# A change to a kernel

A Trainium2 kernel in raw Bass. Each change is traced through the code before it is run; then its result is given, and at the end why.

## The inputs

From the reference program:

~~~python
D_MODEL = 1024
BATCH = 1
SEQ = 256
DEPTH = 2
N_META = 16
EPS = 1e-6
GATE_CLAMP = 1.0 - 1e-6
CONV_DIM = D_MODEL // 2
CONV_K = 31
MLA_HEADS = D_MODEL // 128
Q_RANK = D_MODEL // 4
KV_RANK = D_MODEL // 8
NOPE_DIM = 64
ROPE_DIM = 32
V_DIM = 64
QK_DIM = NOPE_DIM + ROPE_DIM
ROPE_BASE = 10000.0
Q_BLOCK = 128
HGRN_HEADS = D_MODEL // 256
HGRN_DK = 128
HGRN_DV = (D_MODEL // 2) // HGRN_HEADS
HGRN_CHUNK = 64
D_FF = 4 * D_MODEL
N_BRANCH = 3
SPLIT_SIZES = (
    2 * CONV_DIM,
    Q_RANK,
    KV_RANK,
    ROPE_DIM,
    HGRN_HEADS * HGRN_DK,
    HGRN_HEADS * HGRN_DK,
    HGRN_HEADS * HGRN_DV,
    HGRN_HEADS * HGRN_DV,
    N_BRANCH * D_MODEL,
)
SPLIT_POINTS = tuple(int(s) for s in np.cumsum(SPLIT_SIZES)[:-1])
N_IN = int(sum(SPLIT_SIZES))
DEEPNORM_ALPHA = (2.0 * DEPTH) ** 0.25
DEEPNORM_BETA = (8.0 * DEPTH) ** -0.25
LN_EPS = 1e-5
N_ATTN_HEADS = 8
REL_BUCKETS = 32
REL_MAX_DIST = 2048
A_HEADS = 8
A_HEAD_DIM = D_MODEL // 16
A_BLOCK = 128
def setup_inputs(seed=0):
    out = dict(first_inputs(seed))
    for name, value in second_inputs(seed + 1).items():
        if name != "x":
            out[name + "_2"] = value
    return out
def setup_inputs(seed=0):
    import zlib
    import numpy as np
    out = dict(_drawn_inputs(seed))
    spreads = {}
    factors = {'conv_ln_b': 4.386,
     'q_a_norm_g': 3.512,
     'q_norm_g': 3.492,
     'k_norm_g': 3.84,
     'rel_bias_2': 4.632,
     'ab_conv_2': 2.825,
     'ab_head_norm_2': 34.105,
     'c_gate_b_2': 8.0,
     'c_cmp_pos_2': 4.663,
     'moe_br_g_2': 7.07,
     'moe_br_e_2': 26.068}
    for name, (base, spread) in spreads.items():
        noise = np.random.default_rng([zlib.crc32(name.encode()), seed]).standard_normal(out[name].shape)
        drawn = base * np.exp(spread * noise) if base else spread * noise
        out[name] = jnp.asarray(drawn.astype(out[name].dtype))
    for name, factor in factors.items():
        out[name] = (out[name] * factor).astype(out[name].dtype)
    return out
~~~

## The kernel

This version passes the check below. Parts that the changes do not touch are left out, as marked.

~~~python
from contextlib import ExitStack
import numpy as np
import concourse.bass as bass
from concourse import mybir
F32 = mybir.dt.float32
F32R = mybir.dt.float32r
I32 = mybir.dt.int32
ALU = mybir.AluOpType
ACT = mybir.ActivationFunctionType
AX = mybir.AxisListType
D = 1024
KT = D // 128
# ... lines 13 to 15 left out
T = SEQ + N_META
TOK1 = [(0, 128), (128, 128), (256, T - 256)]
TP = 288
EPS = 1e-6
CLAMP = 1.0 - 1e-6
CONV_K = 31
HEADS = 8
NOPE, ROPE, QK, VD = 64, 32, 96, 64
# ... lines 24 to 34 left out
GROUP = NEXP // 4
# ... lines 36 to 39 left out
CHUNK = 1024
RING = 4
ROUTED_RING = 6
SPLIT = 4
# ... lines 44 to 58 left out
def weight_stream(i):
# ... lines 60 to 80 left out
        for half in range(2):
# ... lines 82 to 87 left out
    moe = lambda l: experts(i["moe_w_gate_2"][l], i["moe_w_up_2"][l], i["moe_w_down_2"][l])
# ... lines 89 to 109 left out
PARAMS, NPAR = layout(
# ... lines 111 to 119 left out
KEPT = NCONST - 384
# ... lines 121 to 162 left out
def constants():
# ... lines 164 to 178 left out
    half = ROPE // 2
# ... lines 180 to 188 left out
    put("eps", np.tile([EPS, LN_EPS], (128, 1)))
    put("rank", np.tile([4.0, 3.0, 2.0, 1.0], (128, 1)))
    return out
class Lane:
    def __init__(self, eng, step):
        self.eng, self.step, self.count = eng, step, {}
    def __call__(self, ins, sem=None):
        sem = sem or self.step
# ... lines 197 to 201 left out
        self.chunks, self.marks, self.known = [], {}, ()
        self.first, self.routed = {}, {}
        self.slot, self.turn, self.before, self.last = [], [], [], {}
        self.by_pool = []
# ... lines 206 to 212 left out
        before = self.last.get(slot)
# ... lines 214 to 216 left out
        self.last[slot] = n
# ... lines 218 to 223 left out
class Follower:
    def __init__(self, splits, split):
        self.splits, self.split, self.next, self.paused = splits, split, 0, False
        self.ceilings = [splits.first["moe", l, "gate", 0, 0] for l in range(2)] + [len(splits.chunks)]
# ... lines 228 to 233 left out
    def to(self, n):
        while self.next < n:
            self.one()
# ... lines 237 to 251 left out
        assert key not in self.of, key
# ... lines 253 to 269 left out
def build_program(nc, stream, params, consts, x_in, out, scratch):
    n_chunks = stream.shape[0] // 128
    with ExitStack() as ctx:
        def sb(name, *shape, dtype=F32, stack=ctx):
            return stack.enter_context(nc.sbuf_tensor(name, [128, *shape], dtype))
        sems = {}
        def sem(name):
            if name not in sems:
                sems[name] = ctx.enter_context(nc.semaphore(name))
            return sems[name]
# ... lines 280 to 286 left out
        RS = sb("RS", TP)
# ... lines 288 to 293 left out
        size = 212000 // 4 - ((RING + 2 * SPLIT) * CHUNK + 5 * KT * T + 8 * TP + NPAR + KEPT + 16 * 256 + 2 * TP + 264 + 120 + 64)
# ... lines 295 to 335 left out
        used = [0]
        def at_region(*shape):
            n = int(np.prod(shape))
            v = region[:, used[0] : used[0] + n]
            used[0] += n
            assert used[0] <= region.shape[1], (used[0], region.shape)
            if len(shape) == 2:
                return v.rearrange("p (a b) -> p a b", a=shape[0])
            if len(shape) == 3:
                return v.rearrange("p (a b c) -> p a b c", a=shape[0], b=shape[1])
            return v
        HC = at_region(4, T + CONV_K - 1)
        CO = at_region(4, T)
        HB = at_region(4, TP)
        HK = at_region(4, TP)
        HQ = at_region(4, TP)
        HG = at_region(4, T)
        HV = at_region(3, 512)
        HR = RS[:, :T]
        CQ = at_region(2, T)
        CKV = at_region(T)
        MV = HV
        KR = at_region(T)
        work = used[0]
        LV = [at_region(4, TP) for _ in range(5)]
        LV += [SQ[:, 4 * TP * j : 4 * TP * j + 4 * TP].rearrange("p (h t) -> p h t", h=4) for j in range(2)]
        HAT = at_region(3, 4, TP)
        NEAR = at_region(3, 4, SB)
# ... lines 364 to 366 left out
        with ExitStack() as first:
            sb("unused_first", 4 * KT * T, stack=first)
            HN_HI, low = (sb(f"HN_{p}", k, T, dtype=F32R, stack=first) for p, k in (("HI", KT), ("LO", KT - 1)))
            assert (2 * KT - 1) * T <= 16 * 256
            assert used[0] + T <= size
            sb("unused_behind", 16 * 256 - (2 * KT - 1) * T + used[0], stack=first)
            BUCKET = GATES[0][:, 0:2, :].rearrange("p a b -> p (a b)")[:, :384]
            HN_LO = [low[:, k, :] for k in range(KT - 1)] + [sb("HN_LAST", T, dtype=F32R, stack=first)[:, :]]
# ... lines 375 to 380 left out
        used[0] = work
        QH = at_region(HEADS, T)
        KH = at_region(HEADS, T)
        RSQ = at_region(HEADS, T)
        P2 = [at_region(3, T) for _ in range(2)] + [SQ[:, : 3 * T].rearrange("p (i t) -> p i t", i=3)]
        PT2 = [at_region(432) for _ in range(2)]
        OT = CO
        HO = HB
        used[0] = 0
        AQ = at_region(KT, 256)
        AK = at_region(KT, 256)
        AV = at_region(2, 512)
        BV = at_region(2, 512)
        BIN = at_region(8, 259)
        BC = at_region(8, 256)
        SBO = at_region(4, 256)
        YAB = at_region(KT, 256)
        ROWS = SQ[:, :2048].rearrange("p (r t) -> p r t", r=8)
        COLS = at_region(16)
        P = [GATES[1][:, :, :].rearrange("p k t -> p (k t)")[:, 512 * j : 512 * j + 512].rearrange("p (i t) -> p i t", i=2) for j in range(4)]
        P += [MIX[:, :, :].rearrange("p k t -> p (k t)")[:, 512 * j : 512 * j + 512].rearrange("p (i t) -> p i t", i=2) for j in range(2)]
        PT = [at_region(384) for _ in range(4)]
        PAIRS = [GATES[1][:, :, :].rearrange("p k t -> p (k t)")[:, 1024 * j : 1024 * j + 1024] for j in range(2)]
        PAIRS += [MIX[:, :, :].rearrange("p k t -> p (k t)")[:, :1024]]
        PAIRS = [p.rearrange("p (b i t) -> p b i t", b=2, i=2) for p in PAIRS]
        PC = YAB[:, 0, :].rearrange("p (i h n) -> p i h n", i=2, h=HEADS)
        PCS = YAB[:, 1, :48].rearrange("p (a i h) -> p a i h", a=3, i=2)
        PCT = BIN[:, :, :].rearrange("p a b -> p (a b)")[:, : HEADS * 256].rearrange("p (h t) -> p h t", h=HEADS)
        KC = at_region(30)
        VC = at_region(2, 128)
# ... lines 411 to 416 stand in the diff
        def cst(name, lo=0, n=None, rows=128):
            at, w = CONSTS[name]
            return CST[:rows, at + lo : at + lo + (w if n is None else n)]
        def ones(k, m):
            return cst("ones", 0, m, k)
        ident = lambda k: cst("ident", 0, k, k)
# ... lines 423 to 427 left out
        splits = Splits()
        def ring_slot(n):
            s = splits.slot[n]
# ... lines 431 to 434 left out
        def _(pe):
            state = {"n": 0, "held": None, "release": []}
            keys = {}
            def filled(done):
                splits.marks[keys.pop(done.name)] = (len(splits.chunks), state["n"])
            def mm(dst, w, x, start=True, stop=True, done=None):
                if isinstance(w, tuple):
                    mm(dst, w[0], x[0], start, False)
                    mm(dst, w[0], x[1], False, False)
                    mm(dst, w[1], x[0], False, stop, done)
                    return
                ins = nc.tensor.matmul(dst, w, x, start=start, stop=stop, skip_group_check=True)
                if done is not None:
                    ins.then_inc(done, 1)
                    filled(done)
                elif state["release"]:
                    ins.then_inc(state["release"].pop(0), 1)
            def turn(dst, src, k, done=None):
                ins = nc.tensor.transpose(dst, src, ident(k))
                if done is not None:
                    ins.then_inc(done, 1)
                    filled(done)
            def columns(w, lo, n):
                return tuple(p[:, lo : lo + n] for p in w) if isinstance(w, tuple) else w[:, lo : lo + n]
            def chunk(split=False, routed=None, by_pool=False):
                n = state["n"]
                splits.place(routed)
                state["n"] += 1
                state["release"] += [state["held"]] if state["held"] is not None else []
                state["held"] = split_used if split else w_used
                if split:
                    i = len(splits.chunks)
                    splits.chunks.append(n)
                    splits.by_pool.append(by_pool)
                    pe.wait_ge(split_pool if by_pool else split_lo, splits.by_pool.count(by_pool))
                    return W_HI[:, i % SPLIT, :], W_LO[:, i % SPLIT, :]
                pe.wait_ge(arrived[splits.slot[n]], 16 * splits.turn[n])
                return ring_slot(n)
# ... lines 473 to 476 left out
            def project(key, x, n=T, chunks=1, ready=None, by_pool=False):
                dst, done = take(*key)
                for c in range(chunks):
                    w = chunk(isinstance(x(0), tuple), by_pool=by_pool)
                    for k in range(KT):
                        last = c == chunks - 1 and k == KT - 1
# ... lines 483 to 485 left out
            def tokens(key, x, tiles):
                dsts = [take(*key, i) for i in range(len(tiles))]
                for c in range(4):
                    w = chunk(isinstance(x(0, 0, 128), tuple))
                    splits.marks[(*key, "chunks")] = (len(splits.chunks), state["n"])
                    for i, (lo, n) in enumerate(tiles):
                        for k in range(2):
                            last = c == 3 and k == 1
# ... lines 494 to 565 left out
            def branch_out(l, b, c):
                src, name = ((CO, "conv_done"), (HO, "hgrn_done"), (OT, None))[b]
                ready = till(name, 4 * l) if name else lambda k: banks.await_read(pe, ("pv", l, k))
# ... lines 569 to 796 left out
            def mean_part(r, k):
# ... lines 798 to 800 left out
                banks.await_read(pe, ("moe", r // 2, "total", k // 2) if r % 2 else ("y_out", r // 2, k))
# ... lines 802 to 818 left out
                pe.wait_ge(sem("before"), l + 1)
# ... lines 820 to 877 left out
            def wide(l, part, e, c):
# ... lines 879 to 881 left out
                for k in range(2):
                    if (part, e) == ("gate", 0):
                        pe.wait_ge(sem("x_split"), KT * (2 * l + 2) + 2 * c + k + 1)
                    for j in range(4):
                        dst, done = outs[j // 2]
                        last = c == 3 and k == 1
# ... lines 888 to 890 left out
                return banks.tile(("moe", l, "total", q)), banks.filled(("moe", l, "total", q))
# ... lines 892 to 901 left out
            def rows(l, part, e, c):
                s = e // GROUP - 1
                key = ("moe", l, part, e)
                dst, done = again(*key) if c else take(*key, bank=(0, 2)[part == "up"])
                w = expert_chunk(l, part, e, c)
                for k in range(2):
                    at = slice(128 * s, 128 * s + 128)
                    last = c == 3 and k == 1
                    mm(dst[:, :], (XG_HI[:, 2 * c + k, at], XG_LO[:, 2 * c + k, at]), columns(w, 512 * k, 512), c + k == 0, last, done if last else None)
            def rows_turn(l, e):
                banks.await_read(pe, ("moe", l, "up", e))
                dst, done = take("moe", l, "turned", e, bank=2)
                for c in range(4):
                    turn(dst[:, 128 * c : 128 * c + 128], HS[:, 128 * c : 128 * c + 128], 128, done if c == 3 else None)
            def rows_down(l, e, c):
                s, first = e // GROUP - 1, e % GROUP + c == 0
                outs = [take("moe", l, "rows", s, h, bank=1 + 2 * h) if first else again("moe", l, "rows", s, h) for h in range(2)]
                w = expert_chunk(l, "down", e, c)
                if c == 0:
                    banks.await_read(pe, ("moe", l, "turned", e))
                for h, (dst, done) in enumerate(outs):
                    last = e % GROUP == GROUP - 1 and c == 3
                    mm(dst[:, :], (HS_HI[:, c, :], HS_LO[:, c, :]), columns(w, 512 * h, 512), first, last, done if last else None)
            def scatter(l, s):
                for m in range(KT):
                    if m % 4 == 0:
                        banks.await_read(pe, ("moe", l, "rows", s, m // 4))
                    dst, done = total(l, m // 2)
                    for p, tile in enumerate((XG_HI, XG_LO)):
                        mm(dst[:, 256 * (m % 2) : 256 * (m % 2) + 256], slot_rows(tile, s)[:, m, :], DT[:, s, :], False, p == 1 and s == 2,
                           done if p == 1 and s == 2 and m % 2 else None)
            def moe_lead(l):
                splits.marks["moe", l, "start"] = (len(splits.chunks), state["n"])
# ... lines 935 to 947 left out
            def c_in():
# ... lines 949 to 956 left out
                for i in range(2):
                    dst, done = take("c_gate", i)
                    mm(dst[:, :24], ones(1, 128), par("cgbias", 1), True, False)
                    for k in range(KT):
                        mm(dst[:, :24], ht_tok(k, 128 * i, 128), PAR[:, at + 24 * k : at + 24 * k + 24], False, k == 7, done if k == 7 else None)
            def compress(s, c):
                if c == 0:
# ... lines 964 to 978 stand in the diff
                hid = CHID[:, 2 * s + 1, :]
                for g in range(1 + s):
                    dst, done = take("c_cmp", s, g)
                    for j in range(2):
                        wt = w[:, 256 * s + 128 * j : 256 * s + 128 * j + 128]
                        if s == 0:
# ... lines 985 to 987 left out
            def c_windows(h):
# ... lines 989 to 996 left out
            def c_products(h):
                c_windows(h)
# ... lines 999 to 1005 left out
            def c_compressed_turn():
                pe.wait_ge(sem("compressed_probs"), 1)
                for p in range(4):
                    dst, done = take("compressed_turned", p)
                    for h in (2 * p, 2 * p + 1):
                        for i in range(2):
                            at = 256 * (h % 2) + 128 * i
                            turn(dst[:15, at : at + 128], PC[:, i, h, :15], 128, done if (h % 2, i) == (1, 1) else None)
# ... lines 1014 to 1029 left out
            for name, *args in SCHEDULE:
                if name in steps:
                    steps[name](*args)
                splits.marks["step", name, *args] = (len(splits.chunks), state["n"])
            splits.known = frozenset(splits.chunks)
            assert state["n"] == n_chunks, (state["n"], n_chunks)
        def bc(ap, shape):
            return ap.to_broadcast(shape)
# ... lines 1038 to 1042 left out
        def _(act):
            lane = Lane(act, sem("scalar_step"))
            def split(s, n):
                act.wait_ge(arrived[splits.slot[n]], 16 * splits.turn[n])
# ... lines 1047 to 1049 left out
            follow = Follower(splits, split)
            def fn(dst, src, f, sem_=None, **kw):
                lane(nc.scalar.activation(dst, src, f, **kw), sem_)
            def fn_free(dst, src, f, key, **kw):
                nc.scalar.activation(dst, src, f, **kw).then_inc(banks.freed(key), 1)
                banks.await_read(act, key)
                follow(key)
            def wait_bank(*key):
                return banks.await_(act, key)
            def evacuate(key, dst, n=T, f=ACT.Copy, rows=128, **kw):
                fn_free(dst, wait_bank(*key)[:rows, :n], f, key, **kw)
# ... lines 1061 to 1064 left out
            def bounds():
                act.wait_ge(sem("lower_bound_args"), 1)
                fn(ST[:, 8:16], ST[:, 8:16], ACT.Exp, sem("lower_bound_exps"))
# ... lines 1068 to 1075 left out
            def norm(r):
# ... lines 1077 to 1089 left out
                for k in range(KT):
                    act.wait_ge(sem("normed"), KT * r + k + 1)
                    if r % 2:
                        fn(FN_HI[r // 2][:, k, :], HN[:, k, at:], ACT.Copy, sem("norm_high"))
                    else:
                        fn(HN_HI[:, k, :], HN[:, k, :], ACT.Copy, sem("hn_high"))
# ... lines 1096 to 1112 left out
            def mla_in(l):
# ... lines 1114 to 1120 left out
                fn_free(KR[NOPE:QK, :], wait_bank("rope", l)[NOPE:QK, :T], ACT.Copy, ("rope", l))
# ... lines 1122 to 1149 left out
            def hgrn_exps(l, j):
# ... lines 1151 to 1154 left out
                fn(x, x, ACT.Exp, sem("level_exps"))
            def hgrn_far(l):
                rows = lambda src, n: src.rearrange("p (h t) -> p h t", h=4)
                fn_free(HAT[:, 0, :, 128:256], rows(wait_bank("far", l, 0)[:, :], 128), ACT.Copy, ("far", l, 0))
# ... lines 1159 to 1176 left out
            def hgrn_place(l, a):
                banks.await_read(act, ("near", l, a))
                n = 4 if a < 2 else 1
                for r in range(n):
                    lo, at = 128 * a + SB * r, slice(SB * r, SB * r + SB)
                    fn(HAT[at, a, :, lo : lo + SB], NEAR[at, a, :, :], ACT.Copy, sem("near_placed") if r == n - 1 else None)
# ... lines 1183 to 1207 left out
            def turned_key_rows(l):
                act.wait_ge(sem("key_turned"), l + 1)
                fn(KH[NOPE:QK, :, :], bc(MU[NOPE:QK, None, :T], [ROPE, HEADS, T]), ACT.Copy, sem("keys_turned"))
# ... lines 1211 to 1215 left out
            def att_scores(l, h):
                act.wait_ge(sem("att_max"), HEADS * l + h + 1)
                s = 16 * (h % 3)
                for i, (lo, n) in enumerate(TOK1):
                    p = P2[h % 3][:n, i, : lo + n]
                    fn(p, p, ACT.Exp, sem("att_exps"), scale=QUERY_SCALE[:n, i, h : h + 1], bias=SM[:n, s + 4 + i : s + 5 + i], accum_out=SM[:n, s + 8 + i : s + 9 + i])
            def att_turn(l, h):
                src = wait_bank("att_turned", l, h)
                if h >= 2:
                    wait_bank("pv", l, h // 2 - 1)
# ... lines 1226 to 1236 left out
            def ff2(l, half):
                for m in range(KT):
                    wait_bank("ff2", l, half, m)
# ... lines 1240 to 1263 left out
            def gate_rows():
                banks.await_read(act, ("gate_cols",))
                floors = COLS[:, :].rearrange("p (i c) -> p i c", i=2)[:, :, 4:8]
                fn(floors, floors, ACT.Exp, sem("floors"))
# ... lines 1268 to 1270 left out
            def a_scores(h):
                act.wait_ge(sem("a_max"), h + 1)
                s = 32 + 16 * (h % 2)
                for i in range(2):
                    p = P[h % 2][:, i, : 128 * i + 128]
                    fn(p, p, ACT.Exp, sem("a_exps"), bias=SM[:, s + 4 + i : s + 5 + i], accum_out=SM[:, s + 8 + i : s + 9 + i])
# ... lines 1277 to 1285 left out
            def b_scores(h):
# ... lines 1287 to 1289 left out
                for i in range(2):
                    act.wait_ge(sem("b_masked"), 2 * h + i + 1)
                    p = P[2 + h % 2][:, i, : 128 * i + 128]
                    fn(p, p, ACT.Exp, sem("b_exps"), bias=COLS[:, 8 * i + h : 8 * i + h + 1])
# ... lines 1294 to 1319 left out
            def x_high(tiles):
                for k in tiles:
                    fn(X_HI[:, k, :], HT[:, k, :], ACT.Copy, sem("x_hi"))
            def x_tok_high(l, i):
                for h in range(2):
                    fn(XK_HI[:, i, 512 * h : 512 * h + 512], wait_bank("x_tok", l, i, h), ACT.Copy, sem("x_tok_hi"))
            def abreast(l, *step):
                follow.to(min(splits.marks["step", step[0], l, *step[1:]][0] + SPLIT - 1, splits.first["moe", l, "last"] + 1))
            def moe_lead(l):
                first = lambda part, e, c=0: splits.first["moe", l, part, e, c]
                ahead = SPLIT - 1
                follow.to(first("gate", 0) + 2)
                x_tok_high(l, 0)
                follow.to(first("gate", 0) + 3)
                x_tok_high(l, 1)
                follow.to(first("gate", 0) + 5)
                for i in range(2):
                    act.wait_ge(sem("group_max"), l + 1)
                    s = RT[:, 56 + 4 * i : 60 + 4 * i]
                    fn(s, RT[:, 20 * i : 20 * i + 4], ACT.Exp, sem("group_exps"), bias=RT[:, 42 + i : 43 + i], accum_out=RT[:, 44 + i : 45 + i])
                act.wait_ge(sem("top_gap"), l + 1)
                fn(RT[:, 46:48], RT[:, 46:48], ACT.Exp, sem("top_exps"))
                follow.to(first("up", 0) + ahead)
                for q in range(2):
                    evacuate(("moe", l, "gate", 0, q), SGM[:, 2 * q : 2 * q + 2, :], 512, ACT.Silu)
                for k in range(KT):
                    follow.to(first("up" if k < 4 else "gate", k // 4, k % 4) + 1 + ahead)
                    if k == 4:
                        evacuate(("slots", l, 0), DT[:, 0:2, :], 512)
                        src = wait_bank("slots", l, 1)
                        fn(DT[:, 2, :], src[:, :256], ACT.Copy)
                        fn_free(SLOTG[:, :], src[:, 256:268], ACT.Copy, ("slots", l, 1))
# ... lines 1352 to 1358 left out
            def gate_out(l, e):
                for q in range(2):
                    act.wait_ge(sem("hidden"), 2 * (GROUP * l + e - 1) + q + 1)
                    evacuate(("moe", l, "gate", e, q), SGM[:, 2 * q : 2 * q + 2, :], 512, ACT.Silu)
# ... lines 1363 to 1366 left out
            def rows(l, part, e, c):
                if (part, c) == ("gate", 3):
                    abreast(l, "rows", part, e, c)
                    evacuate(("moe", l, "gate", e), SGB[:, :], 512, ACT.Silu)
            def rows_turn(l, e):
                abreast(l, "rows_turn", e)
                fn(HS_HI[:, :, :], wait_bank("moe", l, "turned", e)[:, :].rearrange("p (c n) -> p c n", c=4), ACT.Copy, sem("rows_hi"))
            def rows_down(l, e, c):
                if (e % GROUP, c) == (GROUP - 1, 3):
                    abreast(l, "rows_down", e, c)
                    s = e // GROUP - 1
                    for h in range(2):
                        src = wait_bank("moe", l, "rows", s, h)[:, :].rearrange("p (c n) -> p c n", c=4)
                        fn(slot_rows(XG_HI, s)[:, 4 * h : 4 * h + 4, :], src, ACT.Copy, sem("rows_out_hi"))
            def moe_done(l):
                follow.to(splits.first["moe", l, "last"] + 1)
                follow.ceilings.pop(0)
            def c_in():
                for j in range(4):
                    evacuate(("c_src", j), BIN[:, j, :256], 256)
                for j in range(8):
                    evacuate(("c_q", j), AQ[:, j, :], 256, scale=C_SCALE)
                for j in range(4):
                    evacuate(("c_k", j), AK[:, j, :], 256)
                follow(("c_v", "chunks"))
                for i in range(2):
# ... lines 1393 to 1406 stand in the diff
                        evacuate(("c_cmp", s, g), KC[:, :], 30)
                    else:
                        evacuate(("c_cmp", s, g), VC[:15, g, :], 128, rows=15)
            def c_compressed():
                act.wait_ge(sem("compressed_centered"), 1)
                p = PC[:, :, :, :15]
                fn(p, p, ACT.Exp, sem("compressed_exps"))
            def c_compressed_turn():
                act.wait_ge(sem("blocks"), 2)
# ... lines 1416 to 1420 left out
            def c_windows(h):
                c_exps(h, h + 1, ((0, 1), (0, 2), (1, 1), (1, 2)))
            def c_exps(h, maxima, pieces):
                act.wait_ge(sem("c_max"), maxima)
                s = 64 + 20 * (h % 3)
                for i, b in pieces:
                    p = P[2 * (h % 3) + b - 1][:, i, : 128 * i + 128]
                    c = 2 * b + i
                    fn(p, p, ACT.Exp, sem("c_exps"), bias=SM[:, s + 6 + c : s + 7 + c], accum_out=SM[:, s + 12 + c : s + 13 + c])
# ... lines 1430 to 1433 left out
            def c_values(h):
                fn(X_HI[:, h, :], wait_bank("c_pv", h)[:, :256], ACT.Copy, sem("c_high"))
                follow(("c_pv", h))
            steps = locals()
            for name, *args in SCHEDULE:
                follow.paused = name in ("blocks", "compress", "c_gelu", "c_hidden", "c_blocks", "c_windows", "c_compressed", "c_compressed_norm", "c_compressed_turn")
                if name in steps:
                    steps[name](*args)
                follow(("step", name, *args))
        @block.vector
        def _(dve):
            lane = Lane(dve, sem("vector_step"))
            def split(s, n):
                if splits.by_pool[s]:
                    return
                dve.wait_ge(split_hi, s + 1)
                lane(nc.vector.tensor_tensor(W_LO[:, s % SPLIT, :], ring_slot(n), W_HI[:, s % SPLIT, :].bitcast(F32), ALU.subtract), split_lo)
            follow = Follower(splits, split)
            def tt(dst, a, b, op, done=None):
                lane(nc.vector.tensor_tensor(dst, a, b, op), done)
# ... lines 1454 to 1460 left out
            def wait_bank(*key):
                return banks.await_(dve, key)
            def free(ins, *key):
                ins.then_inc(banks.freed(key), 1)
                banks.await_read(dve, key)
                follow(key)
            def split_tile(hi, lo, x, done):
                lane(nc.vector.tensor_copy(hi, x))
                tt(lo, x, hi.bitcast(F32), ALU.subtract, done)
# ... lines 1470 to 1479 left out
            def bound_args():
# ... lines 1481 to 1489 left out
                tt(ST[:, 12:16], l1, ST[:, 16:20], ALU.subtract, sem("lower_bound_args"))
# ... lines 1491 to 1513 left out
            def weighted(r, k):
                at = first_column(r // 2) if r % 2 else 0
                g = par(f"norm{1 + r % 2}{r // 2}")[:, k : k + 1]
                stt(WEIGHTED[:, k, at:], XT[:, k, at:], g, bc(cst("ones", 0, 1), [128, T - at]), ALU.mult, ALU.mult, sem("weighted"))
            def norm(r):
# ... lines 1519 to 1525 left out
                for k in range(KT):
                    stt(HN[:, k, :], XT[:, k, :], g[:, k : k + 1], RS[:, :T], ALU.mult, ALU.mult, sem("normed"))
                if r % 2:
                    for k in range(KT):
                        at = first_column(r // 2)
                        dve.wait_ge(sem("norm_high"), KT * (r // 2) + k + 1)
                        tt(FN_LO[r // 2][:, k, :], HN[:, k, at:], FN_HI[r // 2][:, k, :].bitcast(F32), ALU.subtract, sem("norm_split"))
                else:
                    for k in range(KT):
                        dve.wait_ge(sem("hn_high"), KT * (r // 2) + k + 1)
                        tt(HN_LO[k], HN[:, k, :], HN_HI[:, k, :].bitcast(F32), ALU.subtract, sem("hn_split"))
                if r == 2:
                    zeros()
            def conv_taps(l):
# ... lines 1540 to 1559 left out
                half = CONV_K // 2 + 1
# ... lines 1561 to 1572 left out
            def conv_norm(l):
                mean(("conv_mean", l), MU[:, :T], T, 512)
                tt(CO[:, :, :], CO[:, :, :], bc(MU[:, None, :T], [128, 4, T]), ALU.subtract, sem("conv_centered"))
            def conv_var(l):
                reciprocal_root(("conv_var", l), CONV_ROOT)
                tt(CO[:, :, :], CO[:, :, :], bc(CONV_ROOT[:, None, :], [128, 4, T]), ALU.mult, sem("conv_scaled"))
# ... lines 1579 to 1607 left out
            def hgrn_spans(l):
                for a in range(2):
                    lane(nc.vector.memset(HAT[:, a, :, 128 * a : 128 * a + 128], 0.0))
                for j, n in enumerate(SPANS):
# ... lines 1612 to 1614 left out
                    tt(to_early, bc(ref, list(early.shape)), early, ALU.subtract, sem("level_args"))
                b, x = (v[:, :, :].rearrange("p h (g x) -> p (h g) x", x=8) for v in (HB, LV[NS - 1]))
                tt(x, b, bc(b[:, :, 4:5], list(b.shape)), ALU.subtract, sem("level_args"))
# ... lines 1618 to 1647 left out
            def mla_norm(l):
                reciprocal_root(("cq_var", l), RS[:, :T])
                for k in range(2):
                    stt(CQ[:, k, :], CQ[:, k, :], par(f"qa{l}")[:, k : k + 1], RS[:, :T], ALU.mult, ALU.mult, sem("latents") if k else None)
# ... lines 1652 to 1658 left out
            def hgrn_values(l):
# ... lines 1660 to 1664 left out
                tt(MU[r, :T], MU[r, :T], RS[r, :T], ALU.add, sem("key_turned"))
# ... lines 1666 to 1726 left out
            def ff2(l, half):
                for m in range(KT):
                    src = wait_bank("ff2", l, half, m)
# ... lines 1730 to 1740 left out
                lane(nc.vector.tensor_tensor_scan(ROWS[:4, 7, :], bc(cst("ones", 0, 1, 4), [4, 256]), ROWS[:4, 6, :], 0.0, ALU.mult, ALU.add))
# ... lines 1742 to 1762 left out
            def masked_max(key, p, src, bias_, acc, first=None):
                if first is not None:
                    wait_bank(*first)
# ... lines 1766 to 1783 left out
            def b_scores(h):
                if h == 0:
                    follow.paused = True
                for i in range(2):
# ... lines 1788 to 1791 left out
                    tt(P[2 + h % 2][:, i, :n], src[:, :n], cst("causal", 256 - 128 * i, n), ALU.add, sem("b_masked"))
# ... lines 1793 to 1810 left out
            def b_mean(g):
# ... lines 1812 to 1814 left out
                tt(y, y, AQ[:, pair, :], ALU.subtract, sem("b_centered"))
# ... lines 1816 to 1839 left out
            def layer_norm(r):
                mean(("ln_mean", r), MU[:, :256], 256, D)
                for k in range(KT):
                    tt(HT[:, k, :], HT[:, k, :], MU[:, :256], ALU.subtract, sem("ln_centered"))
# ... lines 1844 to 1848 left out
                ts(BEF[:, :], cst("causal", 256, 128), 0.0, None, ALU.is_lt, done=sem("before"))
# ... lines 1850 to 1857 left out
            def ln_scale(r, tiles):
                for k in tiles:
                    if r % 2 == 0 and k < KT - 1:
                        dve.wait_ge(sem("router_read"), (KT - 1) * (r // 2) + k + 1)
                    tt(HT[:, k, :], HT[:, k, :], RS[:, :256], ALU.mult, sem("ln_scaled"))
# ... lines 1863 to 1909 left out
            def x_low(l, tiles):
                for k in tiles:
                    dve.wait_ge(sem("x_hi"), KT * l + k + 1)
                    tt(X_LO[:, k, :], HT[:, k, :], X_HI[:, k, :].bitcast(F32), ALU.subtract, sem("x_split"))
# ... lines 1914 to 1919 left out
            def expert_weights(l):
# ... lines 1921 to 1932 left out
                tt(RT[:, 46:48], RT[:, 52:54], RT[:, 50:52], ALU.subtract, sem("top_gap"))
# ... lines 1934 to 1944 left out
            def wide_hidden(l, e, q):
                at = slice(2 * q, 2 * q + 2)
                hi, lo = hidden_parts[e]
                src = wait_bank("moe", l, "up", e, q)[:, :].rearrange("p (j n) -> p j n", j=2)
                banks.await_read(dve, ("moe", l, "gate", e, q))
                free(nc.vector.tensor_tensor(HE[:, at, :], src, SGM[:, at, :], ALU.mult), "moe", l, "up", e, q)
                tt(HE[:, at, :], HE[:, at, :], bc(GB[:, e : e + 1, :], [128, 2, 256]), ALU.mult)
                split_tile(hi[:, at, :], lo[:, at, :], HE[:, at, :], sem("hidden"))
            def rows(l, part, e, c):
                if (part, c) == ("up", 3):
                    abreast(l, "rows", part, e, c)
                    src = wait_bank("moe", l, "up", e)
                    banks.await_read(dve, ("moe", l, "gate", e))
                    g = e - GROUP
                    free(nc.vector.scalar_tensor_tensor(HS[:, :], src[:, :], SLOTG[:, g : g + 1], SGB[:, :], ALU.mult, ALU.mult), "moe", l, "up", e)
            def rows_turn(l, e):
                abreast(l, "rows_turn", e)
                dve.wait_ge(sem("rows_hi"), (NEXP - GROUP) * l + e - GROUP + 1)
                src = wait_bank("moe", l, "turned", e)[:, :].rearrange("p (c n) -> p c n", c=4)
                free(nc.vector.tensor_tensor(HS_LO[:, :, :], src, HS_HI[:, :, :].bitcast(F32), ALU.subtract), "moe", l, "turned", e)
            def rows_down(l, e, c):
                if (e % GROUP, c) == (GROUP - 1, 3):
                    abreast(l, "rows_down", e, c)
                    s = e // GROUP - 1
                    for h in range(2):
                        dve.wait_ge(sem("rows_out_hi"), 6 * l + 2 * s + h + 1)
                        src = wait_bank("moe", l, "rows", s, h)[:, :].rearrange("p (c n) -> p c n", c=4)
                        hi, lo = (slot_rows(tile, s)[:, 4 * h : 4 * h + 4, :] for tile in (XG_HI, XG_LO))
                        free(nc.vector.tensor_tensor(lo, src, hi.bitcast(F32), ALU.subtract), "moe", l, "rows", s, h)
# ... lines 1974 to 1980 left out
            def abreast(l, *step):
                follow.to(min(splits.marks["step", step[0], l, *step[1:]][0] + SPLIT - 1, splits.first["moe", l, "last"] + 1))
            def moe_lead(l):
                first = lambda part, e, c=0: splits.first["moe", l, part, e, c]
                ahead = SPLIT - 1
                x_low(l, range(2))
                follow.to(first("gate", 0) + 1)
                x_low(l, range(2, 4))
                follow.to(first("gate", 0) + 2)
                x_low(l, range(4, KT))
                follow.to(first("gate", 0) + 3)
                x_tok_low(l, 0)
                follow.to(first("gate", 0) + 4)
                x_tok_low(l, 1)
                follow.to(first("gate", 0) + 5)
                expert_weights(l)
                for k in range(KT):
                    if k == 4:
                        follow.to(first("gate", 1) + ahead)
                        banks.await_read(dve, ("gate_rows", l, 1))
                        wide_hidden(l, 0, 0)
                        follow.to(first("gate", 1) + 1 + ahead)
                        wide_hidden(l, 0, 1)
                    follow.to(first("up" if k < 4 else "gate", k // 4, k % 4) + 1 + ahead)
# ... lines 2005 to 2009 left out
            def moe_done(l):
                follow.to(splits.first["moe", l, "last"] + 1)
                for q in range(4):
                    src = wait_bank("moe", l, "total", q)[:, :].rearrange("p (k n) -> p k n", k=2)
                    x = HT[:, 2 * q : 2 * q + 2, :]
                    ins = nc.vector.scalar_tensor_tensor(x, x, ALPHA, src, ALU.mult, ALU.add)
                    free(ins, "moe", l, "total", q)
                follow.ceilings.pop(0)
            def blocks(s):
                for g in range(2):
                    banks.await_read(dve, ("c_src", 2 * s + g))
                pos = par("pos")
                for g in range(2):
# ... lines 2023 to 2034 stand in the diff
            def c_windows(h):
                s = 64 + 20 * (h % 3)
                if h >= 3:
                    wait_bank("c_turned", h - 3, 1)
                for i in range(2):
# ... lines 2040 to 2053 left out
            def c_compressed():
# ... lines 2055 to 2066 left out
                tt(p, p, bc(top[:, :, :, None], [128, 2, HEADS, 15]), ALU.subtract, sem("compressed_centered"))
            def c_compressed_norm():
# ... lines 2069 to 2075 left out
                tt(p, p, bc(f[:, :, :, None], [128, 2, HEADS, 15]), ALU.mult, sem("compressed_probs"))
# ... lines 2077 to 2079 left out
            def c_norm_windows(h):
# ... lines 2081 to 2089 left out
                for i in range(2):
                    n = 128 * i + 128
                    p = PAIRS[h % 3][:, :, i, :n]
                    tt(p, p, bc(SM[:, s + 2 + i : s + 6 : 2][:, :, None], [128, 2, n]), ALU.mult, sem("c_probs") if i else None)
            steps = locals()
            for name, *args in SCHEDULE:
                follow.paused = name in ("blocks", "compress", "c_gelu", "c_hidden", "c_blocks", "c_windows", "c_compressed", "c_compressed_norm", "c_compressed_turn")
                if name in steps:
                    steps[name](*args)
                follow(("step", name, *args))
        @block.gpsimd
        def _(pool):
            lane = Lane(pool, sem("gpsimd_step"))
            def split(s, n):
                if not splits.by_pool[s]:
                    return
                pool.wait_ge(split_hi, s + 1)
                lane(nc.gpsimd.tensor_tensor(W_LO[:, s % SPLIT, :], ring_slot(n), W_HI[:, s % SPLIT, :].bitcast(F32), ALU.subtract), split_pool)
            follow = Follower(splits, split)
# ... lines 2109 to 2114 left out
            def ff1(l, half):
                for m in range(FH * half, FH * half + FH):
                    banks.await_read(pool, ("ff1", l, m))
                    x = F1[l][:, m % 4, :]
                    if m == 0:
                        pool.wait_ge(sem("normed"), KT * (2 * l + 1) + 1)
                        lane(nc.gpsimd.tensor_tensor(x, x, RS[:, first_column(l) : T], ALU.mult))
                    lane(nc.gpsimd.tensor_tensor(x, x, x, ALU.mult), sem("squared"))
            def ab_in():
                banks.await_(pool, ("aq", 0))
                lane(nc.gpsimd.memset(BIN[:, :, 0:3], 0.0), sem("b_padding"))
            steps = locals()
            for name, *args in SCHEDULE:
                if name in steps:
                    steps[name](*args)
                follow(("step", name, *args))
        @block.sync
        def _(sp):
            sp.dma_start(XT[:, :, :], x_in).then_inc(sem("x_loaded"), 16)
            sp.dma_start(CST[:, :], consts[:, :KEPT]).then_inc(sem("loaded"), 16)
            sp.dma_start(BUCKET, consts[:, KEPT:]).then_inc(sem("loaded"), 16)
            sp.dma_start(PAR[:, :], params).then_inc(sem("loaded"), 16)
            def load(n, row):
                sp.dma_start(ring_slot(n), stream[bass.ds(row, 128), :]).then_inc(arrived[splits.slot[n]], 16)
            maker = {n: split_pool if by_pool else split_lo for n, by_pool in zip(splits.chunks, splits.by_pool)}
# ... lines 2140 to 2145 left out
            for n in range(n_chunks):
                if splits.before[n] is not None:
                    sp.wait_ge(*rank[splits.before[n]])
                if n not in splits.routed:
                    load(n, 128 * n)
                    continue
                l, g, c = splits.routed[n]
# ... lines 2153 to 2162 left out
def experts_order(l):
# ... lines 2164 to 2183 left out
    return s + down(3)[2:3] + row("down", NEXP - 1) + down(3)[3:] + [("scatter", l, 2), ("moe_done", l)]
def schedule():
# ... lines 2186 to 2226 left out
    s += [("b_norm_weights", H4 - 1), ("b_mean", 0), ("b_turn", H4 - 1), ("y_chunks",), ("b_var", 0), ("b_root", 0), ("split_a",), ("b_recip", 0)]
    s += [("b_values", H4 - 1), ("b_mean", 1), ("b_scale", 0), ("b_var", 1), ("b_root", 1), ("b_recip", 1), ("b_scale", 1)]
    for l in range(2):
        if l:
            press = lambda s_, *at: [("compress", s_, c) for c in at]
            s += [("split_x", 1), ("c_in",), ("blocks", 0), ("blocks", 1), ("c_windows", 0), ("c_windows", 1)] + press(0, 0, 1, 2)
# ... lines 2233 to 2239 stand in the diff
                s += ([("c_turn_windows", h)] if h >= 2 else []) + ([("c_split", h - 1)] if h else [])
                s += [("c_scores", j) for j in later] + [("c_values", h)]
            s += [("c_split", HEADS - 1)]
        s += [("y_out", l), ("layer_norm", 2 * l), ("router", l), ("order", l)] + experts_order(l)
        s += [("layer_norm", 2 * l + 1)]
    return s
def kernel(**inputs):
# ... lines 2247 to 2257 left out
    aps = {k: nc.dram_tensor(f"in_{k}", a.shape, _mybir.dt.from_np(a.dtype), kind="ExternalInput").ap() for k, a in arrays.items()}
# ... lines 2259 to 2264 left out
~~~

## The check

Each version is built for the chip and then run in the instruction-level simulator with its race detector on. The run must end, and the outputs must be finite and agree with the reference within bounds. A version can fail by a data race, a semaphore race, a deadlock, NaN or inf, wrong values, a read of memory that it has not written, or a refusal by the build. The simulator fills memory that was never written with NaN and refuses most reads of bytes that still belong to an earlier tile.

## Change 1, to the kernel above

~~~diff
--- before.py
+++ after.py
@@ -411,6 +411,15 @@
         CG = at_region(2, 24)
         BLK = [b.rearrange("p (i n) -> p i n", i=32) for b in (at_region(960), MIX[:, :, :].rearrange("p k t -> p (k t)")[:, 1024:1984])]
         CHID = BC
+        FOLD = at_region(30)
+        with ExitStack() as pressed:
+            sb("unused_mixers", 4 * KT * T + 8 * 256, stack=pressed)
+            first_ = sb("BLK_HALVES0", 32, 64, dtype=F32R, stack=pressed)
+            sb("unused_mixer_region", used[0], stack=pressed)
+            BLK_HALVES = [first_, sb("BLK_HALVES1", 32, 64, dtype=F32R, stack=pressed)]
+            assert used[0] + 2048 <= size
+        pressed_halves = lambda s, c: c % 2 == 0
+        pressed_by_pool = lambda s, c: True
         def par(name, rows=128):
             at, n = PARAMS[name]
             return PAR[:rows, at : at + n]
@@ -964,15 +973,23 @@
                     pe.wait_ge(sem("blocks"), s + 1)
                     take("c_hidden", s)
                 dst, done = again("c_hidden", s)
+                if pressed_halves(s, c):
+                    w = chunk(True, by_pool=pressed_by_pool(s, c))
+                    for j in range(4):
+                        n = 4 * c + j
+                        for p, half in enumerate(w):
+                            end = n == 31 and p == 1
+                            mm(dst[:62, :256], BLK_HALVES[s][:, n, :62], half[:, 256 * j : 256 * j + 256], n + p == 0, end, done if end else None)
+                    return
                 w = chunk()
                 for j in range(4):
                     n = 4 * c + j
                     mm(dst[:30, :256], BLK[s][:, n, :], w[:, 256 * j : 256 * j + 256], n == 0, n == 31, done if n == 31 else None)
             def c_hidden(s):
-                pe.wait_ge(sem("c_gelu"), s + 1)
+                pe.wait_ge(sem("c_pressed"), s + 1)
                 dst, done = take("c_hidden_turned", s)
                 for j in range(2):
-                    turn(dst[:, 32 * j : 32 * j + 30], CHID[:30, 2 * s, 128 * j : 128 * j + 128], 30, done if j else None)
+                    mm(dst[:, 32 * j : 32 * j + 30], CHID[:62, 2 * s, 128 * j : 128 * j + 128], FOLD[:62, :], done=done if j else None)
             def c_blocks(s):
                 w = chunk()
                 banks.await_read(pe, ("c_hidden_turned", s))
@@ -1393,14 +1410,16 @@
                     evacuate(("c_v", i), AV[:, i, :], 512)
                 for i in range(2):
                     evacuate(("c_gate", i), CG[:, i, :], 24, ACT.Sigmoid)
+            def compress(s, c):
+                follow.to(splits.marks["step", "compress", s, c][0] + 1)
             def c_gelu(s):
+                src = wait_bank("c_hidden", s)
+                fn(CHID[:62, 2 * s, :], src[:62, :256], ACT.Copy, sem("c_pressed"))
                 fn(RS[:1, T : T + 1], cst("eps", 0, 1, 1), ACT.Gelu_apprx_tanh)
-                src = wait_bank("c_hidden", s)
-                fn(CHID[:30, 2 * s, :], src[:30, :256], ACT.Gelu_apprx_tanh, sem("c_gelu"))
-                fn(RS[:1, T : T + 1], cst("eps", 0, 1, 1), ACT.Exp)
             def c_hidden(s):
                 src = wait_bank("c_hidden_turned", s)[:, :64].rearrange("p (j n) -> p j n", j=2)[:, :, :30]
-                fn_free(CHID[:, 2 * s + 1, :64].rearrange("p (j n) -> p j n", j=2)[:, :, :30], src, ACT.Copy, ("c_hidden_turned", s))
+                fn_free(CHID[:, 2 * s + 1, :64].rearrange("p (j n) -> p j n", j=2)[:, :, :30], src, ACT.Gelu_apprx_tanh, ("c_hidden_turned", s))
+                fn(RS[:1, T : T + 1], cst("eps", 0, 1, 1), ACT.Exp)
             def c_blocks(s):
                 for g in range(1 + s):
                     if s == 0:
@@ -2023,12 +2042,17 @@
                     x = BIN[:, 2 * s + g, :256].rearrange("p (c r) -> p r c", r=16)
                     for a in range(2):
                         pv = pos[:, 32 * s + 16 * a : 32 * s + 16 * a + 16, None]
-                        tt(BLK[s][:, 16 * a : 16 * a + 16, 15 * g : 15 * g + 15], x[:, :, a : a + 15], bc(pv, [128, 16, 15]), ALU.add,
-                           sem("blocks") if (g, a) == (1, 1) else None)
+                        tt(BLK[s][:, 16 * a : 16 * a + 16, 15 * g : 15 * g + 15], x[:, :, a : a + 15], bc(pv, [128, 16, 15]), ALU.add)
+                lane(nc.vector.tensor_copy(BLK_HALVES[s][:, :, 0:32], cst("ones", 0, 32)[:, None, :].to_broadcast([128, 32, 32])))
+                lane(nc.vector.tensor_copy(BLK_HALVES[s][:, :, 0:30], BLK[s]))
+                tt(BLK_HALVES[s][:, :, 32:62], BLK[s], BLK_HALVES[s][:, :, 0:30].bitcast(F32), ALU.subtract, sem("blocks"))
                 if s == 0:
+                    tt(FOLD[:62, :], cst("ident", 0, 30, 62), cst("ident", 32, 30, 62), ALU.add)
                     lane(nc.vector.memset(PC[:, 0, :, 7:15], NEG))
+            def compress(s, c):
+                follow.to(splits.marks["step", "compress", s, c][0] + 1)
             def c_gelu(s):
-                dve.wait_ge(sem("c_gelu"), s + 1)
+                dve.wait_ge(sem("c_pressed"), s + 1)
                 free(nc.vector.memset(SM[:, 31:32], 0.0), "c_hidden", s)
             def c_scores(h):
                 c_windows(h)
@@ -2233,7 +2257,7 @@
             s += [("c_norm_windows", 0), ("c_norm_windows", 1)] + press(0, 3) + [("c_windows", 2)] + press(0, 4, 5, 6, 7) + [("c_norm_windows", 2), ("c_gelu", 0)]
             s += press(1, 0) + [("c_hidden", 0)] + press(1, 1) + [("c_blocks", 0)] + press(1, 2) + [("c_compressed",)] + press(1, 3)
             s += [("c_turn_windows", 0)] + press(1, 4) + [("c_turn_windows", 1)] + press(1, 5, 6) + [("c_compressed_norm",)] + press(1, 7)
-            s += [("c_gelu", 1), ("c_windows", 3), ("c_hidden", 1), ("c_compressed_turn",), ("c_blocks", 1)]
+            s += [("c_gelu", 1), ("c_hidden", 1), ("c_windows", 3), ("c_compressed_turn",), ("c_blocks", 1)]
             for h in range(HEADS):
                 later = [h + 2] if 2 <= h < HEADS - 2 else []
                 s += ([("c_norm_windows", h)] if h >= 3 else []) + [("c_products", j) for j in later]
~~~

### Trace

1. Hunks in order.
 - Allocation: `FOLD = at_region(30)`. `BLK_HALVES0` is [128, 32, 64] F32R (2048 words) behind `4 * KT * T + 8 * 256` skipped words. `BLK_HALVES1` lies `used[0]` words further.
 - PE `compress`: even c takes a split chunk, with output `dst[:62, :256]`. PE `c_hidden`: matmul with `FOLD` in place of transposes, and semaphore `c_pressed` in place of `c_gelu`.
 - ACT: new `compress`; `c_gelu` copies 62 rows; the Gelu moves into `c_hidden`.
 - DVE: `blocks` fills `BLK_HALVES` and `FOLD`; new `compress`; `c_gelu` waits on `c_pressed`.
 - Schedule: `("c_hidden", 1)` moves before `("c_windows", 3)`.

2. Arithmetic of `compress`. c = 0: n = 0..3, p = 0, 1; start is `n + p == 0`, so only the first matmul clears bits, and its 62 output rows cover quadrants 0 and 1. c = 1: `dst[:30, :256]` with `n == 0` false adds rows 0..29 in full precision. c = 6: n = 24..27, rows 0..61. c = 7: odd, n = 31 carries `done`; `end` in the halves path is never true, and `done` still fires exactly once. Rows 32..61 hold the low-part products. Rows 30, 31 hold products of the ones copied to `[:, :, 0:32]`, so they are written and finite. `FOLD[:62]` is ident columns 0..29 plus 32..61, so row k and row k+32 meet in column k, and rows 30, 31 are zero. Values close.

3. Operand legality. `mm(dst, CHID[:62, ...128], FOLD[:62, :])` gives 128 by 30, both operands fp32, K = 62. j = 1 clears the bank's bits but not j = 0's data, and neither accumulates further; the PSUM rule that `first_mm` clears bits and not data closes it. Pool's `W_LO` split reads and writes SBUF only, so the ban on GpSimd touching PSUM is kept.

4. Who writes `FOLD` before its read? DVE writes it in `blocks(0)` after the increment of `blocks`, so `blocks` at 1 does not cover it. The order has `press(1, 0)` before `("c_hidden", 0)`, and that PE step has `pe.wait_ge(sem("blocks"), s + 1)` with s = 1. The second increment comes from an instruction several DVE operations later through `lane`. Whether `lane` waits on each step is left out, but the DVE queue is FIFO. No fault is shown.

5. Split progress. Let S be the first halves chunk: (0,0), (0,2), (0,4), (0,6) are S..S+3, and (1,0)..(1,6) are S+4..S+7. ACT at `compress(0,0)` runs to S+2, splitting S and S+1, which lies two stream chunks on. Middle: at (1,0) the next is (1,2), three chunks on because of `c_blocks(0)`; in a ring of 4 it needs the slot of (0,7), released by the first matmul of (1,0), whose own split is made by (0,6) at the latest. Last: by (1,6) ACT goes on to S+8, beyond (1,7) and `c_blocks(1)`; that slot is released by (1,6)'s first matmul, whose high part ACT issued before. `W_HI` reuse for S+8 needs S+4 used, which happens at (1,1). DVE returns at once for the by-pool chunks and waits for ACT only at S+8. No cycle appears.

6. `c_pressed` and tables. ACT increments it once per s; PE and DVE wait for s + 1. DVE frees `c_hidden` only after the copy. Gelu is preloaded in `c_gelu` and Exp reloaded after `c_hidden`; with the schedule move no Exp stands between for s = 1, and for s = 0 only `compress(1,0)` copies do. Closed. The extra rows 30..61 of `CHID` are written by ACT before PE reads them.

7. What do the bytes of `BLK_HALVES0` belong to? The `first` block skips `4 * KT * T`, then places `HN_HI` and `HN_LO` under `assert (2 * KT - 1) * T <= 16 * 256`, and reaches region offset `used[0]` by padding to 16 * 256. So a block of 16 * 256 words lies between offset 4·KT·T and the region; the same term stands in `size`. `X_HI` and `X_LO` are used as KT tiles of 256 columns, 8 * 256 words each, together 16 * 256. `BLK_HALVES0`, at 8 * 256 and 2048 words long, would cover exactly the second half: `X_LO`, if the pair lies there in name order. The allocation lines are left out, but if the pair lies in that block, either order puts it on one of the pair.

8. Who still reads that half when `blocks(0)` writes? The schedule is `("split_x", 1), ("c_in",), ("blocks", 0)`: the input is split into high and low parts immediately before `c_in`, and `c_in` projects `c_src`, `c_q`, `c_k`, `c_v` on PE. ACT evacuates in that order: four `c_src`, eight `c_q`, four `c_k`, then `c_v`, whose chunk mark is followed with `follow(("c_v", "chunks"))`.

9. Does DVE wait for the last of these reads? `blocks(0)` begins with `banks.await_read(dve, ("c_src", 2 * s + g))` for g = 0, 1 only. That covers `c_src` 0 and 1. The next DVE writes to the shared half are `tensor_copy(BLK_HALVES[s][:, :, 0:32], ...)` and two more, with no wait on `c_q`, `c_k`, `c_v` or on any PE count.

10. Could the weight split order it? DVE makes `W_LO` for `c_in`'s chunks; a split of chunk s follows `split_hi`, bounded by `SPLIT = 4`, so at best it implies that chunk s - 4 was used. The final chunks of `c_in` are read by PE after DVE has made their low halves, so their activation reads can still be in flight. Following into S onward gives no wait, since `if splits.by_pool[s]: return`. PE reading `X_LO` for the `c_v` tiles and DVE overwriting it are therefore unordered. Apart from the `PC` memset, the old `blocks` wrote only `BLK`, over its own region and MIX, so its short wait sufficed; the new target, if it is the split input, does not have that protection.

11. Later users of the half: `c_values` writes `X_HI`, and `c_split` writes come after DVE's `c_gelu(0)`, which follows every `compress(0, *)`. `BLK_HALVES1` is behind all `at_region` names placed since the last `used[0] = 0` and inside `assert used[0] + 2048 <= size`. Those close.

12. Weighing. Semaphores, fold and ring close. The remaining fault is the write-after-read of the split input under `BLK_HALVES0`: PE's later `c_in` projections against DVE's copies in `blocks(0)`. It rests on the left-out allocation and `c_in` operand lines, but the sizes match exactly. A race detector would meet it before any wrong value is compared. The forecast is a data race.

Verdict before the run: it fails with a data race (chance of passing: 33 in 100).

### Result

The version deadlocked.

~~~text
DeadlockException: Deadlock detected!
simulate(): machine quiescent with 5 timeline(s) still parked — deadlock:
  Core 0: SP is stuck at I-28946 (DMACopy, kernel.py:2162): split_pool (Sem125) is 100 and must be >= 101. Everything found on this core that adds to it has run; PL I-26592 (TensorTensor, kernel.py:2131) is the last in program order.
  Core 0: ACT is stuck at I-18855 (EventSemaphore, just before kernel.py:1066): weights_arrived2 (Sem118) is 1856 and must be >= 1872. SP I-28946 (DMACopy, kernel.py:2162) would add 16, but SP is stuck at it; 37 more instructions would add to it.
  Core 0: PE is stuck at I-11762 (EventSemaphore, just before kernel.py:455): bank_free3 (Sem111) is 76 and must be >= 77. ACT I-18859 (Activation, kernel.py:1071) would add 1, but comes 3 instructions after I-18855, where ACT is stuck; 13 more instructions would add to it.
  Core 0: PL is stuck at I-30593 (EventSemaphore, just after kernel.py:2149): barrier_Pool_Activation_PE_DVE_SP_gather (Sem96) is 0 and must be >= 4. SP I-30590 (Drain, just after kernel.py:2185) would add 1, but comes 428 instructions after I-28946, where SP is stuck; 3 more instructions would add to it.
  Core 0: DVE is stuck at I-24805 (EventSemaphore, just before kernel.py:1474): c_exps (Sem214) is 0 and must be >= 4. ACT I-18871 (Activation, kernel.py:1069) would add 1, but comes 13 instructions after I-18855, where ACT is stuck; 31 more instructions would add to it.
~~~

## Trying a fix

SP wants `split_pool` at 101. Pool has made its 100 splits and stands at the end barrier, so one was never issued. `pressed_by_pool` gives compress chunks to Pool, after the first expert block. A `Follower` starts with `splits.first["moe", 0, "gate", 0, 0]` as its first ceiling; ACT and DVE pop it in `moe_done`, Pool has no such step. Likely the left-out call stops there. Split 101 is then chunk (0,0); SP cannot refill its slot, ACT waits for that load (1856 of 1872), PE for ACT's bank 3, DVE for `c_exps`. Trace step 5 missed it. Pool must lift its ceiling; moving the splits to DVE would undo the choice. Trace steps 7 to 10 likely name a second fault, unreported here: `BLK_HALVES0` needs the `c_v` reads finished.

~~~diff
--- before.py
+++ after.py
@@ -2044,4 +2044,6 @@
                         pv = pos[:, 32 * s + 16 * a : 32 * s + 16 * a + 16, None]
                         tt(BLK[s][:, 16 * a : 16 * a + 16, 15 * g : 15 * g + 15], x[:, :, a : a + 15], bc(pv, [128, 16, 15]), ALU.add)
+                if s == 0:
+                    banks.await_read(dve, ("c_v", 1))
                 lane(nc.vector.tensor_copy(BLK_HALVES[s][:, :, 0:32], cst("ones", 0, 32)[:, None, :].to_broadcast([128, 32, 32])))
                 lane(nc.vector.tensor_copy(BLK_HALVES[s][:, :, 0:30], BLK[s]))
@@ -2148,4 +2150,7 @@
                 banks.await_(pool, ("aq", 0))
                 lane(nc.gpsimd.memset(BIN[:, :, 0:3], 0.0), sem("b_padding"))
+            def moe_done(l):
+                follow.to(splits.first["moe", l, "last"] + 1)
+                follow.ceilings.pop(0)
             steps = locals()
             for name, *args in SCHEDULE:
~~~

Pool now passes the expert chunks, which its `split` returns from, and reaches the compress chunks, so `split_pool` goes past 100 and SP can refill the slot. The wait on `c_v` follows DVE's splits for `c_in`, and ACT's evacuation needs nothing later from DVE, so no cycle should arise. The risk is the left-out look-ahead: after `c_norm_windows`, which is not paused, ACT may reach for a chunk whose slot PE has not released. Values were never compared. Chance of passing: 70 in 100.

The patched version passed the check.

The run confirms the Pool `moe_done`: every Pool split is now issued and the version passes (not run on a chip). The `c_v` wait rests on a guess at left-out lines, and the first run raised no race although DVE had passed `blocks(0)`. It likely adds more order than needed.

## Why change 1 failed

The rule comes from the printed Pool block and `ceilings`: an engine may be given a chunk beyond a ceiling only if its own steps raise that ceiling or carry its follower past it with `follow.to`. The line that stops a follower at its ceiling is left out; that it does so is inferred from the splits that Pool never issued and from the patch that passed. Before the change `compress` took unsplit chunks, so no chunk of Pool's lay behind layer 0's experts and its fixed ceiling did no harm. A chip would hang too, since the increment is never issued (not run); the Trainium skill's page on debugging hangs names an unsatisfiable semaphore wait as a cause.

The trace in hindsight. Step 5 noted that DVE returns on `if splits.by_pool[s]: return` and concluded "No cycle appears" without asking whether Pool's follower reaches those chunks. The two printed `follow.ceilings.pop(0)` lines and a Pool block that prints none pointed to it. The two slots that step 5 traced belong to unsplit chunks, which a matmul does release. It did not trace the slot of a split chunk, for which `maker` makes SP wait on `split_pool` or `split_lo`. Its account of ACT's reach at `compress(0,0)` is wrong too: `c_exps` is still 0, so ACT had not come to that step, yet it already waited for the load that SP holds back. With split 101 as (0,0) and a ring of 4, that load is (0,4), which is S+2, while step 5 had ACT split only S and S+1 there. Step 12's "Semaphores, fold and ring close" repeats the error.

Steps 7 to 10 forecast a race under `BLK_HALVES0`. The first run does not bear it out: DVE was parked at a `c_exps` wait, past `blocks(0)`, and no race was raised. Step 10's "therefore unordered" and step 12's "remaining fault" are thus not shown; they rest on an inferred `X_LO` overlap and an unseen `c_in` operand. The patched version adds a wait on `c_v` there, so its pass does not settle the question. What orders or separates these accesses without that wait is not printed.

To carry over. When work is handed to another engine at a later point in the schedule, check that this engine's own follower can get there: one of its own steps must raise its limit, or move its follower past that limit, before the work is due.
